# A change to a kernel

A Trainium2 kernel in Tile for eight cores. Each change is traced through the code before it is run; then its result is given, and at the end why.

## The inputs

From the reference program:

~~~python
D_MODEL = 1024
BATCH = 1
SEQ = 256
DEPTH = 2
GRID_W = 64
HEAD_DIM = 64
QUERY_BLOCK = 128
ROPE_THETA = 500000.0
ROPE_FRACTION = 4
LN_EPS = 1e-5
NA_HEADS = 4
NA_ROWS = 8
NA_COLS = 16
DIFF_HEADS = 4
DIFF_QK_DIM = 32
DIFF_V_DIM = 2 * DIFF_QK_DIM
POOL_WINDOWS = (2, 4, 8, 16)
POOL_GROUP = 64
POOL_WIDTH = len(POOL_WINDOWS) * POOL_GROUP
DIL_HEADS = 4
DIL_PATTERNS = ((128, 1), (512, 4), (2048, 16))
N_BRANCHES = 4
BRANCH_WIDTH = 256
COLS_NA = 3 * NA_HEADS * HEAD_DIM
COLS_DIFF = 2 * DIFF_HEADS * 2 * DIFF_QK_DIM + DIFF_HEADS * DIFF_V_DIM
COLS_POOL = POOL_WIDTH
COLS_DIL = len(DIL_PATTERNS) * 3 * DIL_HEADS * HEAD_DIM
COLS_GATE = N_BRANCHES * D_MODEL
IN_SPLITS = (COLS_NA, COLS_NA + COLS_DIFF, COLS_NA + COLS_DIFF + COLS_POOL,
             COLS_NA + COLS_DIFF + COLS_POOL + COLS_DIL)
IN_COLS = IN_SPLITS[-1] + COLS_GATE
N_GROUPS = 4
EXPERTS_PER_GROUP = 8
N_EXPERTS = N_GROUPS * EXPERTS_PER_GROUP
TOP_K = 2
D_EXPERT = 512
MOE_BLOCK = 128
def setup_float32(seed: int = 0) -> dict:
    key = jax.random.key(0)
    ks = jax.random.split(key, 23)
    def nrm(k, shape, scale):
        return jax.random.normal(k, shape, jnp.float32) * scale
    L = DEPTH
    return {
        'x': nrm(ks[0], (BATCH, SEQ, D_MODEL), 1.0),
        'emb_ln_g': 1.0 + nrm(ks[1], (D_MODEL,), 0.02),
        'emb_ln_b': nrm(ks[2], (D_MODEL,), 0.02),
        'w_in': nrm(ks[3], (L, D_MODEL, IN_COLS), D_MODEL ** -0.5),
        'b_gate': nrm(ks[4], (L, COLS_GATE), 0.02),
        'na_rpb': nrm(ks[5], (L, NA_HEADS, 2 * NA_ROWS - 1, 2 * NA_COLS - 1), 0.1),
        'diff_lam': nrm(ks[6], (L, 4, DIFF_QK_DIM), 0.1),
        'diff_subln_g': 1.0 + nrm(ks[7], (L, DIFF_V_DIM), 0.02),
        'pool_w': nrm(ks[8], (L, len(POOL_WINDOWS), POOL_GROUP, POOL_GROUP), POOL_GROUP ** -0.5),
        'pool_scale': 1.0 + nrm(ks[9], (L, POOL_WIDTH), 0.02),
        'w_branch': nrm(ks[10], (L, N_BRANCHES, BRANCH_WIDTH, D_MODEL), BETA * BRANCH_WIDTH ** -0.5),
        'w_out': nrm(ks[11], (L, D_MODEL, D_MODEL), BETA * D_MODEL ** -0.5),
        'ln1_g': 1.0 + nrm(ks[12], (L, D_MODEL), 0.02),
        'ln1_b': nrm(ks[13], (L, D_MODEL), 0.02),
        'router_group_w': nrm(ks[14], (L, D_MODEL, N_GROUPS), D_MODEL ** -0.5),
        'router_group_b': nrm(ks[15], (L, N_GROUPS), 0.01),
        'router_expert_w': nrm(ks[16], (L, D_MODEL, N_EXPERTS), D_MODEL ** -0.5),
        'router_expert_b': nrm(ks[17], (L, N_EXPERTS), 0.01),
        'expert_w_gate': nrm(ks[18], (L, N_EXPERTS, D_MODEL, D_EXPERT), D_MODEL ** -0.5),
        'expert_w_up': nrm(ks[19], (L, N_EXPERTS, D_MODEL, D_EXPERT), BETA * D_MODEL ** -0.5),
        'expert_w_down': nrm(ks[20], (L, N_EXPERTS, D_EXPERT, D_MODEL), BETA * D_EXPERT ** -0.5),
        'ln2_g': 1.0 + nrm(ks[21], (L, D_MODEL), 0.02),
        'ln2_b': nrm(ks[22], (L, D_MODEL), 0.02),
    }
def setup_float32(seed=0):
    import zlib
    import numpy as np
    out = dict(_drawn_inputs(seed))
    spreads = {}
    factors = {'b_gate': 8.0,
     'na_rpb': 25.1,
     'diff_lam': 8.0,
     'diff_subln_g': 29.196,
     'pool_scale': 26.596,
     'router_group_b': 47.977,
     'router_expert_b': 31.385}
    for name, (base, spread) in spreads.items():
        noise = np.random.default_rng([zlib.crc32(name.encode()), seed]).standard_normal(out[name].shape)
        drawn = base * np.exp(spread * noise) if base else spread * noise
        out[name] = jnp.asarray(drawn.astype(out[name].dtype))
    for name, factor in factors.items():
        out[name] = (out[name] * factor).astype(out[name].dtype)
    return out
def setup_inputs():
    return {k: jnp.asarray(v).astype(jnp.bfloat16) for k, v in setup_float32(0).items()}
~~~

## The kernel

This version passes the check below. Parts that the changes do not touch are left out, as marked.

~~~python
import math
import numpy as np
import ml_dtypes
from concourse import mybir
import concourse.bass as bass
BF = mybir.dt.bfloat16
F32 = mybir.dt.float32
ACT = mybir.ActivationFunctionType
OP = mybir.AluOpType
AX = mybir.AxisListType
RG = [list(range(8))]
ALPHA2 = 2.0 * (4.0 ** 0.25)
EPS = 1e-5
NEG = -1e30
L = 2
CAP = 64
ENG = (mybir.EngineType.PE, mybir.EngineType.Activation, mybir.EngineType.DVE)
SLOTS = (2, 0, 1)
def input_shard_spec():
    all8 = ("core_a", "core_b", "hbm")
    head = ("core_b", "hbm")
    return {
# ... lines 23 to 31 left out
    }
CB0 = dict(ident=(0, 128), selT=(128, 64), U=(192, 128), ONES=(320, 128), iota=(448, 64), swap=(512, 128))
N0 = 640
CB1 = dict(P12=(0, 128), P3=(128, 128), C12=(256, 256), S12=(512, 256), C3=(768, 256), S3=(1024, 256))
# ... lines 36 to 38 left out
CF = dict(nbig=(130, 1), t=(131, 1), omt=(132, 1),
          eps=(133, 1), colT=(134, 2), colO=(136, 1), teps=(157, 2), nomt=(159, 1), c123=(160, 3), scale=(144, 3), nscale=(147, 3), mhalf=(150, 1), epsp=(151, 4))
NF = 163
def _lam_init(l):
    return 0.8 - 0.6 * math.exp(-0.3 * l)
def _consts():
    b0 = np.zeros((1, 128, N0), np.float32)
    b1 = np.zeros((8, 128, N1), np.float32)
    b2 = np.zeros((8, 128, N2), np.float32)
    cf = np.zeros((8, 128, NF), np.float32)
    def put(arr, tab, c, name, val):
        o, n = tab[name]
        arr[c, :val.shape[0], o:o + n] = val.reshape(val.shape[0], n)
    eye = np.eye(128, dtype=np.float32)
    tok = np.arange(256)
    def rope_rows(dim, rot, scale_pos):
        half = rot // 2
        inv = np.exp(np.arange(half, dtype=np.float64) * (-2.0 * math.log(500000.0) / rot))
        ang = scale_pos.astype(np.float64)[:, None] * inv[None, :]
        cs, sn = np.cos(ang).T, np.sin(ang).T
        C = np.ones((dim, 256)); S = np.zeros((dim, 256)); partner = np.arange(dim)
        C[:half] = cs; C[half:rot] = cs
        S[:half] = -sn; S[half:rot] = sn
        partner[:half] = np.arange(half) + half
        partner[half:rot] = np.arange(half)
        return C, S, partner
    for c in range(8):
        t, hd = c // 4, c % 4
        put(b0, CB0, 0, "ident", eye)
        sel = np.zeros((128, 2, 32), np.float32)
        for p in range(128):
            for u in range(2):
                sel[p, u, u * 16 + p % 16] = 1
        put(b0, CB0, 0, "selT", sel)
        put(b0, CB0, 0, "swap", np.roll(eye, 64, 1))
        Cs, Ss, Ps = [], [], []
        for slot in range(3):
            if t == 0:
                C, S, partner = rope_rows(64, 16, tok)
            elif slot == 0:
                C, S, partner = np.ones((64, 256)), np.zeros((64, 256)), np.arange(64)
            else:
                c1, s1, p1 = rope_rows(32, 8, tok)
                C = np.zeros((64, 256)); S = np.zeros((64, 256))
                partner = np.concatenate([p1, p1 + 32])
                r = slice(0, 32) if slot == 1 else slice(32, 64)
                C[r] = c1; S[r] = s1
            Cs.append(C); Ss.append(S); Ps.append(partner)
        put(b1, CB1, c, "C12", np.concatenate(Cs[:2]))
        put(b1, CB1, c, "S12", np.concatenate(Ss[:2]))
        put(b1, CB1, c, "C3", np.concatenate([Cs[2], Cs[2]]))
        put(b1, CB1, c, "S3", np.concatenate([Ss[2], Ss[2]]))
        P12 = np.zeros((128, 128), np.float32)
        for s in range(2):
            for m in range(64):
                P12[s * 64 + Ps[s][m], s * 64 + m] = 1
        put(b1, CB1, c, "P12", P12)
        P3 = np.zeros((128, 128), np.float32)
        for s in range(2):
            for m in range(64):
                P3[s * 64 + Ps[2][m], s * 64 + m] = 1
        put(b1, CB1, c, "P3", P3)
        mask = np.zeros((3, 256, 256), np.float32)
        if t == 0:
            d = tok[:, None] - tok[None, :]
            mask[0][np.abs(d) > 64] = NEG
            mask[1][(d % 4) != 0] = NEG
            mask[2][(d % 16) != 0] = NEG
        else:
            col = tok % 64
            st = np.clip(col - 8, 0, 48)
            inw = (col[None, :] >= st[:, None]) & (col[None, :] < st[:, None] + 16)
            mask[0][~inw] = NEG
        put(b2, CB2, c, "mask", mask.reshape(3, 2, 128, 256).transpose(2, 0, 1, 3))
        rev = np.zeros((128, 128), np.float32)
        rev[64 * (np.arange(128) // 64) + 63 - np.arange(128) % 64, np.arange(128)] = 8.0 * t
        put(b2, CB2, c, "identb", rev)
        w = (2, 4, 8, 16)[hd]
        PM = np.zeros((256, 256), np.float32)
        for q in range(256):
            lo, hi = max(q - w // 2, 0), min(q + w - 1 - w // 2, 255)
            PM[q, lo:hi + 1] = 1.0 / (hi - lo + 1)
            PM[q, q] -= 1.0
        put(b2, CB2, c, "PM", PM.T.reshape(2, 128, 256).transpose(1, 0, 2))
        put(b0, CB0, 0, "U", np.triu(np.ones((128, 128), np.float32), 1))
        put(b0, CB0, 0, "ONES", np.ones((128, 128), np.float32))
        put(b0, CB0, 0, "iota", np.tile(np.arange(64, dtype=np.float32), (128, 1)))
        pp = np.arange(128)
        one = np.ones((128, 1), np.float32)
        sc = np.float32(64 ** -0.5)
        sc = np.array([[sc, sc, sc] if t == 0 else [sc, 32 ** -0.5, 32 ** -0.5]], np.float32)
        put(cf, CF, c, "scale", one * sc)
        put(cf, CF, c, "nscale", -one * sc)
        put(cf, CF, c, "mhalf", one * -0.5)
        put(cf, CF, c, "epsp", one * np.array([[0, EPS, 0, 4 * EPS]], np.float32))
        put(cf, CF, c, "nbig", one * (NEG if t else 0.0))
        put(cf, CF, c, "t", one * t)
        put(cf, CF, c, "omt", one * (1 - t))
        low = (pp >= 64).astype(np.float32)[:, None]
        put(cf, CF, c, "teps", one * np.array([[t / 64.0, EPS if t else 1.0]], np.float32))
        put(cf, CF, c, "eps", np.where((low > 0) & (t == 1), EPS, 1.0).astype(np.float32))
        put(cf, CF, c, "colT", np.concatenate([low * t * (1 - _lam_init(l)) for l in range(L)], 1))
        put(cf, CF, c, "colO", 1 - low * t)
        put(cf, CF, c, "nomt", one * (t - 1))
        put(cf, CF, c, "c123", one * np.array([[1 - t, 1 - t, t]], np.float32))
    return b0[0].astype(ml_dtypes.bfloat16), b1.astype(ml_dtypes.bfloat16), b2.astype(ml_dtypes.bfloat16), cf
def kernel(tc, ins, outs):
    nc = tc.nc
    out = outs[0]
    V, S, G, T = nc.vector, nc.scalar, nc.gpsimd, nc.tensor
    b0, b1, b2, cf = _consts()
    pp = np.arange(128)
    blk = (((pp[:, None] % 32) == (pp[None, :] % 32)) / 1024.0).astype(np.float32)
    d0 = nc.inline_tensor(b0, name="cst0")
    d4 = nc.inline_tensor(blk, name="cst4")
    d1 = nc.inline_tensor(b1, name="cst1")
    d2 = nc.inline_tensor(b2, name="cst2")
    d3 = nc.inline_tensor(cf, name="cst3")
    with tc.sbuf_pool(name="c", bufs=1) as cp, tc.sbuf_pool(name="w", bufs=1) as wp, \
            tc.sbuf_pool(name="a", bufs=1) as ap_, tc.psum_pool(name="ps", bufs=1) as ps:
        nbank = [0]
        def pk(i, dt=F32):
            nbank[0] += 1
            return ps.tile([128, 512 if dt == F32 else 1024], dt, name=f"k{i}_{nbank[0]}", tag=f"k{i}", bufs=1)
        def warm(kb, n, w=512):
            t = pk(kb)
            for _ in range(n):
                T.matmul(t[:, 0:w], cst0[:, 0:128], cst0[:, 0:w], start=True, stop=True)
        cnt = [0]
        def sb(shape, dt, tag, bufs=1):
            cnt[0] += 1
            return ap_.tile(shape, dt, name=f"{tag}_{cnt[0]}", tag=tag, bufs=bufs)
        xt = cp.tile([128, 256], BF, name="xt")
        nc.sync.dma_start(out=xt[:], in_=bass.AP(ins["x"], 0, [[256, 4], [1024, 32], [1, 256]]))
        BLK = cp.tile([128, 128], F32, name="BLK")
        nc.scalar.dma_start(out=BLK[:], in_=d4[:, :])
        lng = cp.tile([128, 3, 2, 2, 256], BF, name="lng")
        for k, nm in enumerate(("emb_ln_g", "emb_ln_b")):
            nc.scalar.dma_start(out=lng[:, 0, 0, k], in_=bass.AP(ins[nm], 0, [[256, 4], [0, 32], [1, 256]]))
        cst0 = cp.tile([128, N0], BF, name="cst0s")
# ... lines 179 to 181 left out
        cst3 = cp.tile([128, NF], F32, name="cst3s")
        nc.sync.dma_start(out=cst3[:], in_=d3[bass.ds(pid, 1)].rearrange("o p f -> (o p) f"))
        def F(name, i=0, n=None):
            o, w = CF[name]
            return cst3[:, o + i:o + i + (n or 1)]
        def B0(name):
            o, w = CB0[name]
            return cst0[:, o:o + w]
        paced, pending, window = [], [], [4]
        def wdma(out, in_):
            if pending:
                o, i = pending.pop(0)
                nc.sync.dma_start(out=o, in_=i)
            d = nc.sync.dma_start(out=out, in_=in_)
            if len(paced) >= window[0]:
                tc.add_manual_dep(d.ins, paced[-window[0]].ins.name,
                                  mybir.DependencyInfo(mybir.DependencyClass.Sync, mybir.DependencyReason.DATA),
                                  reason="pace")
            paced.append(d)
        w_in = ins["w_in"]
        def load_att(l, between=None):
            watt = wp.tile([128, 8, 640], BF, name=f"watt{l}", tag="watt", bufs=1)
# ... lines 204 to 211 left out
            for i in (6, 7, 0, 3, 1, 4, 2, 5, 8):
                if i == 0 and between:
                    between()
                a, b = cols[i]
# ... lines 216 to 220 left out
        def within(x, hi):
            return nc.s_assert_within(x, 0, hi, skip_runtime_bounds_check_because="index math")
# ... lines 223 to 226 left out
        def load_gate(l):
            wg = wp.tile([128, 8, 2, 256], BF, name=f"wgt{l}", tag="wgt", bufs=1)
# ... lines 229 to 232 left out
            wb = wp.tile([128, 4, 256], BF, name=f"wbr{l}", tag="wbr", bufs=1)
# ... lines 234 to 236 left out
            wo = wp.tile([128, 2, 1024], BF, name=f"wo{l}", tag="wo", bufs=1)
# ... lines 238 to 240 left out
        def load_experts(l):
            for e in range(4):
                exps[l, e] = (wp.tile([128, 8, 512], BF, name=f"eg{l}{e}", tag="eg", bufs=4),
                              wp.tile([128, 8, 512], BF, name=f"eu{l}{e}", tag="eu", bufs=4),
                              wp.tile([128, 4, 1024], BF, name=f"ed{l}{e}", tag="ed", bufs=4))
            order = [(e, q, i) for e in range(4) for q in range(4) for i in (0, 1)]
            order += [(e, q, 2) for p in (0, 2) for q in range(4) for e in (p, p + 1)]
            for e, q, i in order:
                nm = ("expert_w_gate", "expert_w_up", "expert_w_down")[i]
                kk = 4 if i == 2 else 8
                src = ins[nm][l, e].rearrange("(k p) c -> p k c", p=128)
                s = slice(q * kk // 4, (q + 1) * kk // 4)
                wdma(out=exps[l, e][i][:, s, :], in_=src[:, s, :])
        cst1 = cp.tile([128, N1], BF, name="cst1s")
        watt = [load_att(0, lambda: wdma(cst1[:], d1[bass.ds(pid, 1)].rearrange("o p f -> (o p) f"))), None]
        def B1(name):
            o, w = CB1[name]
            return cst1[:, o:o + w]
        rows = cp.tile([42, 128], BF, name="rows")
        G.memset(rows[:], 0.0)
        cst2 = cp.tile([128, N2], BF, name="cst2s")
        wdma(cst2[:], d2[bass.ds(pid, 1)].rearrange("o p f -> (o p) f"))
        def load_rows(start):
            for l in range(L):
                for half in range(2):
                    r0 = l * 4 + half * 2
                    start(out=rows[r0:r0 + 2, :], in_=ins["b_gate"][l].rearrange("(c p) -> c p", p=128)[bass.ds(broff[half], 2), :])
            start(out=rows[8:10, 64:128], in_=ins["diff_subln_g"][:, :])
            start(out=rows[10:26, :], in_=ins["ln1_g"].rearrange("l (k p) -> (l k) p", p=128))
            start(out=rows[26:42, :], in_=ins["ln1_b"].rearrange("l (k p) -> (l k) p", p=128))
        def B2(name):
            o, w = CB2[name]
            return cst2[:, o:o + w]
        ident = B0("ident")
        pid_t = nc.vector.partition_id()
        t4 = nc.s_assert_within(pid_t // 4 * 4, 0, 4, skip_runtime_bounds_check_because="index math")
        nab = cp.tile([128, 2, L, 256], BF, name="nab")
        dlam = cp.tile([128, L, 4, 32], BF, name="dlam")
        pwr = cp.tile([64, L, 64], BF, name="pwr")
        psr = cp.tile([64, L, 64], BF, name="psr")
        rw = cp.tile([128, L, 8, 36], BF, name="rw")
        rb = cp.tile([32, L, 36], BF, name="rb")
        def attn_params(l, start):
            for r in range(4):
                start(
                    out=nab[64 * (r % 2):64 * (r % 2) + 64, r // 2, l].rearrange("p (a b) -> p a b", a=4),
                    in_=bass.AP(ins["na_rpb"], l * 465 + (7 - r) * 31 - 48, [[1, 64], [31, 4], [1, 64]]))
            if l == 0:
                start(out=dlam[:], in_=bass.AP(ins["diff_lam"], 0, [[0, 128], [1, L * 128]]))
                start(out=pwr[:], in_=ins["pool_w"].rearrange("l o c e -> c (l o) e"))
                start(out=psr[:], in_=bass.AP(ins["pool_scale"], 0, [[0, 64], [1, L * 64]]))
        def mlp_params(l, start):
            start(out=rw[:, l, :, 0:4], in_=ins["router_group_w"][l].rearrange("(k p) c -> p k c", p=128))
            start(out=rw[:, l, :, 4:36], in_=ins["router_expert_w"][l].rearrange("(k p) c -> p k c", p=128))
            start(out=rb[:, l, 0:4], in_=bass.AP(ins["router_group_b"], l * 4, [[0, 32], [1, 4]]))
            start(out=rb[:, l, 4:36], in_=bass.AP(ins["router_expert_b"], l * 32, [[0, 32], [1, 32]]))
            for i, nm in enumerate(("ln1", "ln2")):
                for k, gb_ in enumerate("gb"):
                    start(out=lng[:, 1 + i, l, k], in_=bass.AP(ins[f"{nm}_{gb_}"], l * 1024, [[256, 4], [0, 32], [1, 256]]))
        def later(out, in_):
            pending.append((out, in_))
# ... lines 302 to 313 left out
        def derive():
            lt = cp.tile([128, 4, 32], F32, name="lt")
            dl4 = dlam[:].rearrange("p l (a b) d -> p (l a) b d", b=2)
            G.tensor_mul(lt[:], dl4[:, :, 0, :], dl4[:, :, 1, :])
            ls = cp.tile([128, 4], F32, name="ls")
            V.reduce_sum(ls[:], lt[:], axis=AX.X)
            le = cp.tile([128, 4], F32, name="le")
            S.activation(le[:], ls[:], ACT.Exp)
            coef = cp.tile([128, L, 5], F32, name="coef")
            G.memset(coef[:], 1.0)
            for l in range(L):
                lam = cp.tile([128, 1], F32, name=f"lam{l}")
                G.tensor_sub(lam[:], le[:, 2 * l + 1:2 * l + 2], le[:, 2 * l:2 * l + 1])
                G.tensor_scalar(lam[:], lam[:], -_lam_init(l), F("t"), OP.add, OP.mult)
                G.tensor_copy(coef[:, l, 4:5], lam[:])
                G.tensor_copy(coef[:, l, 1:4], F("c123", 0, 3))
            pw = cp.tile([64, L, 64], BF, name="pw")
            G.tensor_mul(pwr[:], pwr[:], psr[:])
            G.tensor_scalar(pw[:], pwr[:], F("omt")[0:64], None, OP.mult)
            return coef, pw
        def derive_rows():
            pb = pk(4, BF)
            T.transpose(pb[:, 0:42], rows[:, :], ident[0:42, 0:42])
            gb = cp.tile([128, 8], F32, name="gb")
            V.tensor_scalar(gb[:], pb[:, 0:8], 0.5, None, OP.mult)
            gl = cp.tile([128, 32], F32, name="gl")
            V.tensor_copy(gl[:], pb[:, 10:42])
            gsub = cp.tile([128, 2], F32, name="gsub")
            V.tensor_mul(gsub[:], pb[:, 8:10], F("colT", 0, 2))
            V.tensor_scalar(gsub[:], gsub[:], F("colO"), None, OP.add)
            return gb, gl, gsub
        def router_tables(l):
            wf = sb([128, 8, 36], F32, "wf")
            g8 = gl[:, l * 8:l * 8 + 8].unsqueeze(2).broadcast_to([128, 8, 36])
            V.scalar_tensor_tensor(wf[:], rw[:, l], -1.0, g8, OP.mult, OP.mult)
            wh = sb([128, 2, 8, 36], BF, "wh")
            V.tensor_copy(wh[:, 0], wf[:])
            V.tensor_sub(wh[:, 1], wf[:], wh[:, 0])
            bB = sb([128, 8, 32], BF, "bB")
            V.tensor_copy(bB[:], gl[:, 16 + l * 8:24 + l * 8].unsqueeze(2).broadcast_to([128, 8, 32]))
            pg = pk(6)
            for i in range(2):
                for kc in range(8):
                    T.matmul(pg[0:32, 0:36], B0("ONES")[:, 0:32], wh[:, i, kc, :], start=(i == 0 and kc == 0), stop=(i == 1 and kc == 7))
            for kc in range(8):
                T.matmul(pg[0:32, 64:100], bB[:, kc, :], rw[:, l, kc, :], start=(kc == 0), stop=(kc == 7))
            gs = sb([32, 2, 36], F32, "gs")
            V.tensor_copy(gs[:, 0], pg[0:32, 0:36])
            V.tensor_add(gs[:, 1], pg[0:32, 64:100], rb[:, l, :])
            return wh, gs
        def layer_norm(v, st, eps, i, li, kb, mid=None, late=None):
# ... lines 365 to 369 left out
            if mid:
                mid()
            warm(6, 3, 256)
            V.tensor_add(mv[:, 0:2], pst[:, 0:2], F("epsp", 2 * eps, 2))
            V.scalar_tensor_tensor(mv[:, 2:3], mv[:, 0:1], mv[:, 0:1], mv[:, 1:2], OP.mult, OP.subtract, reverse1=True)
            G.tensor_tensor(mv[:, 3:4], mv[:, 2:3], F("mhalf"), OP.pow)
            x1 = sb([128, 256], F32, "x1")
            V.scalar_tensor_tensor(x1[:], v[:], mv[:, 0:1], lng[:, i, li, 0, :], OP.subtract, OP.mult)
            if late:
                late()
            hb = sb([128, 256], BF, "hb", 2)
            V.scalar_tensor_tensor(hb[:], x1[:], mv[:, 3:4], lng[:, i, li, 1, :], OP.mult, OP.add)
            def full():
                h32 = sb([128, 256], F32, "h32", 2)
                V.scalar_tensor_tensor(h32[:], x1[:], mv[:, 3:4], lng[:, i, li, 1, :], OP.mult, OP.add)
                return h32
            return hb, mv, full
        def exchange(dst, src, **kw):
            with tc.collective(replica_groups=RG, shared_outs=[dst], sems=1) as cc:
                inc = cc.remote_dma_broadcast_einops(dst, src, remote_sem=cc.sems[0], **kw)
                cc.wait_inc(cc.sems[0], inc, acquire=[dst])
        def gather_hT(hb):
            tp = pk(6, BF)
            for cc_ in range(2):
                T.transpose(tp[:, cc_ * 128:cc_ * 128 + 128], hb[:, cc_ * 128:cc_ * 128 + 128], ident)
            hTl = sb([128, 256], BF, "hTl", 2)
            V.tensor_copy(hTl[:], tp[:, 0:256])
            hT = sb([128, 8, 256], BF, "hall")
            exchange(hT[:], hTl[:], repeat="R p f -> S p R f")
            return hT
        def reduce_tokens(part, h32, tag, fill=None):
            rec = sb([128, 2, 1024], BF, tag, 1)
            exchange(rec[:].rearrange("p u f -> p (u f)"), part[:].rearrange("p u f -> p (u f)"),
                     rearrange="R (S t) f -> S (R t) f")
            if fill:
                fill()
            pv = pk(5)
            sel = B0("selT").rearrange("p (u m) -> p u m", u=2)
            for u in range(2):
                for j in range(4):
                    T.matmul(pv[32 * j:32 * j + 32, 0:256], sel[:, u, :], rec[:, u, j * 256:(j + 1) * 256],
                             start=(u == 0), stop=(u == 1), tile_position=(0, 32 * j))
            v = sb([128, 256], F32, "v")
            st = sb([128, 2], F32, "st", 2)
            V.scalar_tensor_tensor(v[:], h32[:], ALPHA2, pv[:, 0:256], OP.mult, OP.add, accum_out=st[:, 0:1])
            return v, st
        with tc.manual_schedule(engines={mybir.EngineType.PE, mybir.EngineType.Activation, mybir.EngineType.DVE}):
# ... lines 417 to 422 left out
            for l in range(L):
                W = watt[l]
                wg, wb, wo = gates_w[l]
                def mov(kc):
                    j, c2 = kc // 2, kc % 2
                    return hT[:, :, c2 * 128 + j * 32:c2 * 128 + j * 32 + 32]
                mk = B2("mask").rearrange("p (s n) -> p s n", s=3)
                sS = [pk(0), pk(1), pk(2)]
                def masks():
                    for sl in range(3):
                        T.matmul(sS[sl][:], ident, mk[:, sl, :], start=True, stop=False)
                    for q in range(2):
                        T.matmul(sS[0][:, q * 256:q * 256 + 256], B2("identb"), nab[:, q, l, :], start=False, stop=False)
                if l > 0:
                    masks()
                    warm(3, 6)
                else:
                    warm(3, 8)
                hTv = sb([128, 4, 2, 256], BF, "xs")
                for c2 in range(2):
# ... lines 443 to 455 left out
                def two(x):
                    return x.unsqueeze(1).broadcast_to([128, 2, 256])
                def project(blk, dst):
                    for kc in range(8):
                        T.matmul(dst, W[:, kc, blk * 128:blk * 128 + 128], mov(kc), start=(kc == 0), stop=(kc == 7))
                def values(t2):
                    for kc in range(8):
                        T.matmul(pvv[:, t2 * 256:t2 * 256 + 256], hTv[:, kc // 2, kc % 2, t2 * 128:t2 * 128 + 128],
                                 W[:, kc, 384:640], start=(kc == 0), stop=(kc == 7))
                project(2, p3[:, 0:256])
                S.copy(raw[:, 512:768], p3[:, 0:256])
                project(0, p12[:, 0:256])
                T.matmul(p3[:, 256:512], B1("P3"), raw[:, 512:768], start=True, stop=True)
# ... lines 469 to 471 left out
                project(1, p12[:, 256:512])
                S.copy(raw[:, 0:512], p12[:])
                V.tensor_mul(qa[:], raw[:, 0:512].rearrange("p (a n) -> p a n", a=2), two(B1("C12")))
                values(0)
# ... lines 476 to 478 left out
                sh = pk(4)
                T.matmul(sh[:, 0:256], B0("swap"), qk3[:], start=True, stop=True)
                S.copy(k3s[:], sh[0:64, 0:256])
                values(1)
                S.copy(vv[:].rearrange("p t s d -> p (t s d)"), pvv[:])
                if l == 0:
                    masks()
                def score(sl, q):
                    d = sS[sl][:, q * 256:q * 256 + 256]
                    if sl < 2:
                        pr_ = slice(64 * sl, 64 * sl + 64)
                        T.matmul(d, qk12[pr_, 0, q * 128:q * 128 + 128], qk12[pr_, 1, :], start=False, stop=(q == 1))
                    else:
                        T.matmul(d, qk3[0:64, q * 128:q * 128 + 128], k3s[:], start=False, stop=(q == 1))
                for q in range(2):
# ... lines 494 to 500 left out
                E = sb([128, 2, 3, 256], BF, "E")
# ... lines 502 to 512 left out
                for sl in SLOTS:
                    V.reduce_max(mx[:, :, sl], sS[sl][:].rearrange("p (q n) -> p q n", q=2), axis=AX.X)
                    V.tensor_scalar(nb[:, :, sl], mx[:, :, sl], F("nscale", sl), None, OP.mult)
                    for q in range(2):
                        S.activation(E[:, q, sl, :], sS[sl][:, q * 256:q * 256 + 256], ACT.Exp, bias=nb[:, q, sl:sl + 1],
                                     scale=F("scale", sl), accum_out=den[:, q, sl:sl + 1])
                V.tensor_reduce(nbm[:], nb[:], op=OP.min, axis=AX.X)
                V.tensor_sub(dd[:], nb[:], nbm[:].unsqueeze(2).broadcast_to([128, 2, 3]))
                S.activation(ex[:].rearrange("p q s -> p (q s)"), dd[:].rearrange("p q s -> p (q s)"), ACT.Exp, scale=F("nomt"))
                V.tensor_copy(dlt[:], sh[0:64, 256:512])
                if l == 0:
                    coef, pw = derive()
                pgs = [pk(5), pk(6)]
                def gate(half, ch):
                    for kc in range(8):
                        T.matmul(pgs[half][:, ch * 256:ch * 256 + 256], wg[:, kc, half, ch * 128:ch * 128 + 128], mov(kc), start=(kc == 0), stop=(kc == 7))
                po = pk(3)
                pts = {}
                def flip(sl, kb):
                    tp = pk(kb, BF)
                    for q in range(2):
                        for kc in range(2):
                            T.transpose(tp[:, kc * 256 + q * 128:kc * 256 + q * 128 + 128], E[:, q, sl, kc * 128:kc * 128 + 128], ident)
                    pt = sb([128, 2, 256], BF, "pt", 3)
                    if sl != SLOTS[2]:
                        V.tensor_copy(pt[:].rearrange("p a n -> p (a n)"), tp[:, 0:512])
                    else:
                        S.copy(pt[:, 0, :], tp[:, 0:256])
                        V.tensor_copy(pt[:, 1, :], tp[:, 256:512])
                    pts[sl] = pt
                def attend(sl):
                    for q in range(2):
                        for kc in range(2):
                            T.matmul(po[:, q * 256 + sl * 64:q * 256 + sl * 64 + 64], pts[sl][:, kc, q * 128:q * 128 + 128],
                                     vv[:, kc, sl, :], start=(sl == SLOTS[0] and q == 0 and kc == 0), stop=(sl == SLOTS[2] and kc == 1 and q == 1))
                gate(0, 0)
                gate(0, 1)
                pl_ = pk(4)
                plo = sb([128, 2, 64], F32, "plo")
                for q in range(2):
                    T.matmul(pl_[:, q * 64:q * 64 + 64], dlt[:, q * 128:q * 128 + 128], pw[:, l, :], start=True, stop=True)
                S.copy(plo[:].rearrange("p q d -> p (q d)"), pl_[:, 0:128])
                flip(SLOTS[0], 7)
                gate(1, 0)
                flip(SLOTS[1], 4)
                attend(SLOTS[0])
                gate(1, 1)
                V.tensor_mul(ec[:, :, 0:3], ex[:], coef[:, l, 0:3].unsqueeze(1).broadcast_to([128, 2, 3]))
                V.tensor_mul(ec[:, :, 3:5], ex[:, :, 1:3], coef[:, l, 3:5].unsqueeze(1).broadcast_to([128, 2, 2]))
                flip(SLOTS[2], 7)
                attend(SLOTS[1])
                for q in range(2):
                    V.scalar_tensor_tensor(dd[:, q], den[:, q], F("omt"), ex[:, q], OP.mult, OP.mult, accum_out=ds_[:, q:q + 1])
                for q in range(2):
                    V.tensor_scalar(rr[:, q], den[:, q], F("t"), ds_[:, q:q + 1], OP.mult, OP.add)
                V.reciprocal(rr[:], rr[:])
                V.tensor_mul(ww[:, :, 3:5], rr[:, :, 1:3], ec[:, :, 3:5])
                V.tensor_mul(ww[:, :, 0:3], rr[:], ec[:, :, 0:3])
# ... lines 571 to 579 left out
                for q in range(2):
                    V.scalar_tensor_tensor(oB[:, q], p4[:, q, 2, :], ww[:, q, 4:5], plo[:, q], OP.mult, OP.add)
                for q in range(2):
                    V.scalar_tensor_tensor(oB[:, q], p4[:, q, 1, :], ww[:, q, 3:4], oB[:, q], OP.mult, OP.add)
                for q in range(2):
                    V.scalar_tensor_tensor(osq[:, q], oB[:, q], 1.0, oB[:, q], OP.mult, OP.mult, accum_out=ms[:, q, 0:1])
                V.tensor_scalar(ms[:, :, 1], ms[:, :, 0], F("teps", 0), F("teps", 1), OP.mult, OP.add)
                G.tensor_tensor(ms[:, :, 0], ms[:, :, 1], F("mhalf").broadcast_to([128, 2]), OP.pow)
                for q in range(2):
                    V.scalar_tensor_tensor(oA[:, q], p4[:, q, 1, :], ww[:, q, 1:2], oA[:, q], OP.mult, OP.add)
                for q in range(2):
                    V.scalar_tensor_tensor(yt2[:, q, 0, :], p4[:, q, 2, :], ww[:, q, 2:3], oA[:, q], OP.mult, OP.add)
                V.tensor_mul(yt2[:, :, 1, :], oB[:], ms[:, :, 0:1].broadcast_to([128, 2, 64]))
                if l == 0:
                    gb, gl, gsub = derive_rows()
                warm(7, 10 if l else 6)
                tp = pk(4, BF)
                for q in range(2):
                    T.transpose(tp[:, q * 128:q * 128 + 128], yt2[:, q].rearrange("p h d -> p (h d)"), ident)
                yT = sb([128, 256], BF, "yT", 2)
                V.tensor_scalar(yT[:], tp[:, 0:256], gsub[:, l:l + 1], None, OP.mult)
                warm(7, 10)
                yall = sb([128, 8, 256], BF, "ye")
                exchange(yall[:], yT[:], repeat="R p f -> S p R f")
                th = sb([128, 2, 512], BF, "th")
                for half in range(2):
                    for ch in range(2):
                        S.activation(th[:, half, ch * 256:ch * 256 + 256], pgs[half][:, ch * 256:ch * 256 + 256], ACT.Tanh,
                                     bias=gb[:, l * 4 + half * 2 + ch:l * 4 + half * 2 + ch + 1], scale=0.5)
                V.tensor_scalar(th[:], th[:], 1.0, None, OP.add)
                pj = [pk(0), pk(1)]
                ymine = sb([128, 2, 3, 256], BF, "E")[:].rearrange("p a b n -> p (a b) n")[:, 0:4, :]
# ... lines 612 to 619 left out
                mg = sb([128, 2, 512], BF, "mg")
                pjb = sb([128, 512], BF, "pjb")
                S.copy(pjb[:], pj[1][:])
                V.tensor_mul(mg[:, 0], th[:, 0], pj[0][:])
                V.tensor_mul(mg[:, 1], th[:, 1], pjb[:])
                mrg = sb([128, 2, 256], BF, "mrg")
                for ch in range(2):
                    V.tensor_add(mrg[:, ch].rearrange("p (u r w) -> p r u w", u=2, r=8),
                                 mg[:, 0, ch * 256:ch * 256 + 256].rearrange("p (r u w) -> p r u w", r=8, u=2),
                                 mg[:, 1, ch * 256:ch * 256 + 256].rearrange("p (r u w) -> p r u w", r=8, u=2))
                warm(5, 5)
                mixp = sb([128, 2, 1024], BF, "yp")
                for u in range(2):
                    for hf in range(2):
                        px = pk((2, 3, 7, 4)[u * 2 + hf])
                        for ch in range(2):
                            T.matmul(px[:], mrg[:, ch, u * 128:u * 128 + 128], wo[:, ch, hf * 512:hf * 512 + 512],
                                     start=(ch == 0), stop=(ch == 1))
                        (S.copy if hf == 0 else V.tensor_copy)(mixp[:, u, hf * 512:hf * 512 + 512], px[:])
                tabs = []
                v, st = reduce_tokens(mixp, h32, "yr", fill=lambda: (warm(1, 5), tabs.append(router_tables(l))))
                wh, gs = tabs[0]
                vh = sb([128, 2, 256], BF, "vh")
                tpv = pk(0, BF)
                vT = sb([128, 4, 128], BF, "vT")
                pl = pk(1)
                def split_hi():
                    S.copy(vh[:, 0], v[:])
                def split_lo():
                    V.tensor_sub(vh[:, 1], v[:], vh[:, 0])
                hb, mv, full = layer_norm(v, st, 1, 1, l, 7, mid=split_hi, late=split_lo)
                hall = sb([128, 4, 2, 256], BF, "hall")
                exchange(hall[:].rearrange("p j u c -> p (j u c)"), hb[:], repeat="R (w t) c -> S (R t) (w c)", sizes=dict(w=8))
                for i in range(2):
                    for c2 in range(2):
                        T.transpose(tpv[:, (i * 2 + c2) * 128:(i * 2 + c2) * 128 + 128], vh[:, i, c2 * 128:c2 * 128 + 128], ident)
                S.copy(vT[:].rearrange("p a n -> p (a n)"), tpv[:, 0:512])
                warm(6, 2, 256)
                k = 0
                for iv, iw in ((0, 0), (0, 1), (1, 0)):
                    for kc in range(8):
                        j, c2 = kc // 2, kc % 2
                        T.matmul(pl[0:32, 0:36], vT[:, iv * 2 + c2, j * 32:j * 32 + 32], wh[:, iw, kc, :], start=(k == 0), stop=(k == 23))
                        k += 1
                lg = sb([32, 36], F32, "lg")
                sm = sb([32, 32], F32, "sm", 2)
                V.tensor_scalar(mv[:, 4:5], mv[:, 3:4], 1.0, None, OP.mult)
                V.scalar_tensor_tensor(lg[:], gs[:, 0], mv[0:32, 0:1], pl[0:32, 0:36], OP.mult, OP.subtract)
                V.scalar_tensor_tensor(lg[:], lg[:], mv[0:32, 4:5], gs[:, 1], OP.mult, OP.add)
                V.reduce_max(sm[:, 0:1], lg[:, 0:4], axis=AX.X)
                V.tensor_scalar(sm[:, 4:8], lg[:, 0:4], sm[:, 0:1], NEG, OP.is_lt, OP.mult)
                em = sb([32, 32], F32, "em")
                V.tensor_add(em[:].rearrange("p (g e) -> p g e", g=4), lg[:, 4:36].rearrange("p (g e) -> p g e", g=4),
                             sm[:, 4:8].unsqueeze(2).broadcast_to([32, 4, 8]))
                V.max(sm[:, 8:16], em[:])
                V.tensor_scalar(sm[:, 16:17], sm[:, 8:9], -1.0, None, OP.mult)
                ee = sb([32, 32], F32, "ee")
                S.activation(ee[:], em[:], ACT.Exp, bias=sm[:, 16:17])
                V.tensor_scalar(sm[:, 1:2], sm[:, 0:1], -1.0, None, OP.mult)
                eg4 = sb([32, 4], F32, "eg4")
                S.activation(eg4[:], lg[:, 0:4], ACT.Exp, bias=sm[:, 1:2], accum_out=sm[:, 2:3])
                eg = sb([32, 32], F32, "egm")
                V.scalar_tensor_tensor(eg[:], em[:], sm[:, 9:10], ee[:], OP.is_ge, OP.mult, accum_out=sm[:, 17:18])
                V.tensor_mul(sm[:, 18:19], sm[:, 17:18], sm[:, 2:3])
                V.reciprocal(sm[:, 19:20], sm[:, 18:19])
                gg = sb([32, 32], F32, "gg", 2)
                V.tensor_scalar(gg[:], eg[:], sm[:, 19:20], None, OP.mult)
                gr = sb([128, 2, 4], F32, "gr")
                exchange(gr[:].rearrange("p u e -> p (u e)"), gg[:], rearrange="R (u t) (S e) -> S (R t) (u e)", sizes=dict(u=2, e=4))
                h32 = full()
                grf = gr[:].rearrange("p u e -> p (u e)")
                warm(6, 8, 256)
                mk8 = sb([128, 8], BF, "mk8")
                V.tensor_scalar(mk8[:], grf, 0.0, None, OP.is_gt)
                pc = pk(2)
                T.matmul(pc[:, 0:8], B0("U"), mk8[:], start=True, stop=False)
                T.matmul(pc[:, 4:8], B0("ONES"), mk8[:, 0:4], start=False, stop=True)
                po8 = sb([128, 8], F32, "po8")
                V.tensor_scalar(po8[:], mk8[:], -10000.0, 10000.0, OP.mult, OP.add)
                pob = sb([128, 8], BF, "pob")
                V.tensor_add(pob[:], po8[:], pc[:, 0:8])
                T.matmul(pc[:, 8:12], B0("ONES"), mk8[:, 0:4], start=True, stop=False)
                T.matmul(pc[:, 8:12], B0("ONES"), mk8[:, 4:8], start=False, stop=True)
                yp = sb([128, 2, 1024], BF, "yp")
                grb = grf.unsqueeze(2).broadcast_to([128, 8, 64])
                over = []
                def routed(p):
                    first = p == 0
                    sel = sb([128, 2, 256], BF, "sel")
                    if first:
                        warm(6, 8, 256)
                        rank = pob
                    else:
                        rank = sb([128, 8], BF, "rank")
                        V.tensor_scalar(rank[:], pob[:], -64.0 * p, None, OP.add)
                    gsel = sb([128, 2, 256], BF, "gsel")
                    for u in range(2):
                        V.tensor_tensor(sel[:, u].rearrange("p (e s) -> p e s", s=64), B0("iota").unsqueeze(1).broadcast_to([128, 4, 64]),
                                        rank[:, u * 4:u * 4 + 4].unsqueeze(2).broadcast_to([128, 4, 64]), OP.is_equal)
                    (G if first else V).tensor_mul(gsel[:].rearrange("p u (e s) -> p (u e) s", s=64),
                                                   sel[:].rearrange("p u (e s) -> p (u e) s", s=64), grb)
                    xs = sb([128, 8, 256], BF, "xs")
                    for k2 in range(4):
                        px = pk((3, 4, 5, 7)[k2])
                        for i in range(2):
                            for u in range(2):
                                T.matmul(px[:, i * 256:i * 256 + 256], hall[:, k2, u, i * 128:i * 128 + 128], sel[:, u, :],
                                         start=(u == 0), stop=(u == 1))
                        (S.copy if k2 % 2 == 0 else V.tensor_copy)(xs[:, 2 * k2:2 * k2 + 2, :].rearrange("p a n -> p (a n)"), px[:])
                    if first:
                        cnt_ = sb([1, 1], F32, "cnt")
                        cni = sb([1, 1], mybir.dt.int32, "cni", 2)
                        V.reduce_max(cnt_[:], pc[0:1, 8:12], axis=AX.X)
                        V.tensor_copy(cni[:], cnt_[:])
                        over.append(cni)
                    def up(e):
                        eg_, eu_, ed_ = exps[l, e]
                        pgu = pk(e)
                        for kc in range(8):
                            for i, wt in enumerate((eg_, eu_)):
                                for m in range(4):
                                    T.matmul(pgu[:, i * 256 + m * 64:i * 256 + m * 64 + 64], wt[:, kc, m * 128:m * 128 + 128],
                                             xs[:, kc, e * 64:e * 64 + 64], start=(kc == 0 and i == 0 and m == 0),
                                             stop=(kc == 7 and i == 1 and m == 3), skip_group_check=True)
                        tg = sb([128, 256], F32, "tg", 2)
                        S.activation(tg[:], pgu[:, 0:256], ACT.Tanh, scale=0.5)
                        p1 = sb([128, 256], F32, "p1", 2)
                        V.scalar_tensor_tensor(p1[:], tg[:], 1.0, pgu[:, 0:256], OP.add, OP.mult)
                        hh = sb([128, 4, 64], BF, "hh", 4)
                        V.tensor_mul(hh[:].rearrange("p a n -> p (a n)"), p1[:], pgu[:, 256:512])
                        return hh
                    ye = sb([128, 2, 1024], BF, "ye")
                    def down(pr2, hx):
                        for hf in range(2):
                            py = pk(4 + hf + 2 * pr2)
                            for m in range(4):
                                for i in range(2):
                                    T.matmul(py[64 * i:64 * i + 64, :], hx[i][:, m, :], exps[l, 2 * pr2 + i][2][:, m, hf * 512:hf * 512 + 512],
                                             start=(m == 0), stop=(m == 3), tile_position=(0, 64 * i))
                            S.copy(ye[:, pr2, hf * 512:hf * 512 + 256], py[:, 0:256])
                            V.tensor_copy(ye[:, pr2, hf * 512 + 256:hf * 512 + 512], py[:, 256:512])
                    hx = [up(0), up(1), up(2)]
                    tp = pk(6, BF)
                    for pr2 in range(2):
                        for u in range(2):
                            T.transpose(tp[:, (pr2 * 2 + u) * 128:(pr2 * 2 + u) * 128 + 128], gsel[:, u, pr2 * 128:pr2 * 128 + 128], ident)
                    gsT = sb([128, 2, 2, 128], BF, "gsT")
                    S.copy(gsT[:].rearrange("p a b n -> p (a b n)"), tp[:, 0:512])
                    hx.append(up(3))
                    down(0, hx[0:2])
                    down(1, hx[2:4])
                    for u in range(2):
                        for hf in range(2):
                            px = pk(u * 2 + hf)
                            for pr2 in range(2):
                                T.matmul(px[:], gsT[:, pr2, u, :], ye[:, pr2, hf * 512:hf * 512 + 512], start=(pr2 == 0), stop=(pr2 == 1))
                            d = yp[:, u, hf * 512:hf * 512 + 512]
                            if first:
                                (S.copy if hf == 0 else V.tensor_copy)(d, px[:])
                            else:
                                V.tensor_add(d, d, px[:])
                routed(0)
                most = nc.values_load(over[0][0:1, 0:1], engines=ENG, min_val=0, max_val=256,
                                      skip_runtime_bounds_check_because="a count of 256 tokens")
                with tc.If(most > CAP):
                    for p in range(1, 4):
                        routed(p)
                v, st = reduce_tokens(yp, h32, "yr", fill=lambda: warm(7, 3, 256))
                hb, mv, full = layer_norm(v, st, 1, 2, l, 4)
                if l + 1 < L:
                    hT = gather_hT(hb)
                    h32 = full()
            fin = sb([128, 4, 2, 256], BF, "hall")
            exchange(fin[:].rearrange("p j u c -> p (j u c)"), hb[:], repeat="R (w t) c -> S (R t) (w c)", sizes=dict(w=8))
            for u in range(2):
                nc.sync.dma_start(out=bass.AP(out, u * 16 * 1024, [[32 * 1024, 8], [1024, 16], [256, 4], [1, 256]]), in_=fin[:, :, u, :])
~~~

## The check

Each version is built for the chip and then run in the instruction-level simulator with its race detector on. The run must end, and the outputs must be finite and agree with the reference within bounds. A version can fail by a data race, a semaphore race, a deadlock, NaN or inf, wrong values, a read of memory that it has not written, or a refusal by the build. The simulator fills memory that was never written with NaN and refuses most reads of bytes that still belong to an earlier tile. Tile gives a tile its slot at its first write; tiles of one tag take their slots in the order in which the code first writes them, while other ready work may be reordered; a deadlock over slots is found when the kernel is built.

## Change 1, to the kernel above

~~~diff
--- before.py
+++ after.py
@@ -120,7 +120,7 @@
             PM[q, lo:hi + 1] = 1.0 / (hi - lo + 1)
             PM[q, q] -= 1.0
         put(b2, CB2, c, "PM", PM.T.reshape(2, 128, 256).transpose(1, 0, 2))
-        put(b0, CB0, 0, "U", np.triu(np.ones((128, 128), np.float32), 1))
+        put(b0, CB0, 0, "U", np.triu(np.ones((128, 128), np.float32), 1) - 512 * eye)
         put(b0, CB0, 0, "ONES", np.ones((128, 128), np.float32))
         put(b0, CB0, 0, "iota", np.tile(np.arange(64, dtype=np.float32), (128, 1)))
         pp = np.arange(128)
@@ -635,7 +635,11 @@
                         for ch in range(2):
                             T.matmul(px[:], mrg[:, ch, u * 128:u * 128 + 128], wo[:, ch, hf * 512:hf * 512 + 512],
                                      start=(ch == 0), stop=(ch == 1))
-                        (S.copy if hf == 0 else V.tensor_copy)(mixp[:, u, hf * 512:hf * 512 + 512], px[:])
+                        if u * 2 + hf == 3:
+                            S.copy(mixp[:, u, 512:768], px[:, 0:256])
+                            V.tensor_copy(mixp[:, u, 768:1024], px[:, 256:512])
+                        else:
+                            (S.copy if hf == 0 else V.tensor_copy)(mixp[:, u, hf * 512:hf * 512 + 512], px[:])
                 tabs = []
                 v, st = reduce_tokens(mixp, h32, "yr", fill=lambda: (warm(1, 5), tabs.append(router_tables(l))))
                 wh, gs = tabs[0]
@@ -668,54 +672,46 @@
                 V.scalar_tensor_tensor(lg[:], lg[:], mv[0:32, 4:5], gs[:, 1], OP.mult, OP.add)
                 V.reduce_max(sm[:, 0:1], lg[:, 0:4], axis=AX.X)
                 V.tensor_scalar(sm[:, 4:8], lg[:, 0:4], sm[:, 0:1], NEG, OP.is_lt, OP.mult)
+                V.tensor_scalar(sm[:, 1:2], sm[:, 0:1], -1.0, None, OP.mult)
                 em = sb([32, 32], F32, "em")
                 V.tensor_add(em[:].rearrange("p (g e) -> p g e", g=4), lg[:, 4:36].rearrange("p (g e) -> p g e", g=4),
                              sm[:, 4:8].unsqueeze(2).broadcast_to([32, 4, 8]))
                 V.max(sm[:, 8:16], em[:])
                 V.tensor_scalar(sm[:, 16:17], sm[:, 8:9], -1.0, None, OP.mult)
                 ee = sb([32, 32], F32, "ee")
-                S.activation(ee[:], em[:], ACT.Exp, bias=sm[:, 16:17])
-                V.tensor_scalar(sm[:, 1:2], sm[:, 0:1], -1.0, None, OP.mult)
                 eg4 = sb([32, 4], F32, "eg4")
                 S.activation(eg4[:], lg[:, 0:4], ACT.Exp, bias=sm[:, 1:2], accum_out=sm[:, 2:3])
+                S.activation(ee[:], em[:], ACT.Exp, bias=sm[:, 16:17])
+                V.reciprocal(sm[:, 18:19], sm[:, 2:3])
                 eg = sb([32, 32], F32, "egm")
                 V.scalar_tensor_tensor(eg[:], em[:], sm[:, 9:10], ee[:], OP.is_ge, OP.mult, accum_out=sm[:, 17:18])
-                V.tensor_mul(sm[:, 18:19], sm[:, 17:18], sm[:, 2:3])
-                V.reciprocal(sm[:, 19:20], sm[:, 18:19])
                 gg = sb([32, 32], F32, "gg", 2)
-                V.tensor_scalar(gg[:], eg[:], sm[:, 19:20], None, OP.mult)
+                V.reciprocal(sm[:, 19:20], sm[:, 17:18])
+                V.tensor_scalar(gg[:], eg[:], sm[:, 19:20], sm[:, 18:19], OP.mult, OP.mult)
                 gr = sb([128, 2, 4], F32, "gr")
                 exchange(gr[:].rearrange("p u e -> p (u e)"), gg[:], rearrange="R (u t) (S e) -> S (R t) (u e)", sizes=dict(u=2, e=4))
                 h32 = full()
                 grf = gr[:].rearrange("p u e -> p (u e)")
-                warm(6, 8, 256)
+                warm(6, 12)
                 mk8 = sb([128, 8], BF, "mk8")
                 V.tensor_scalar(mk8[:], grf, 0.0, None, OP.is_gt)
                 pc = pk(2)
                 T.matmul(pc[:, 0:8], B0("U"), mk8[:], start=True, stop=False)
                 T.matmul(pc[:, 4:8], B0("ONES"), mk8[:, 0:4], start=False, stop=True)
-                po8 = sb([128, 8], F32, "po8")
-                V.tensor_scalar(po8[:], mk8[:], -10000.0, 10000.0, OP.mult, OP.add)
-                pob = sb([128, 8], BF, "pob")
-                V.tensor_add(pob[:], po8[:], pc[:, 0:8])
                 T.matmul(pc[:, 8:12], B0("ONES"), mk8[:, 0:4], start=True, stop=False)
                 T.matmul(pc[:, 8:12], B0("ONES"), mk8[:, 4:8], start=False, stop=True)
                 yp = sb([128, 2, 1024], BF, "yp")
                 grb = grf.unsqueeze(2).broadcast_to([128, 8, 64])
                 over = []
+                pob = sb([128, 8], F32, "pob")
                 def routed(p):
                     first = p == 0
                     sel = sb([128, 2, 256], BF, "sel")
-                    if first:
-                        warm(6, 8, 256)
-                        rank = pob
-                    else:
-                        rank = sb([128, 8], BF, "rank")
-                        V.tensor_scalar(rank[:], pob[:], -64.0 * p, None, OP.add)
                     gsel = sb([128, 2, 256], BF, "gsel")
                     for u in range(2):
-                        V.tensor_tensor(sel[:, u].rearrange("p (e s) -> p e s", s=64), B0("iota").unsqueeze(1).broadcast_to([128, 4, 64]),
-                                        rank[:, u * 4:u * 4 + 4].unsqueeze(2).broadcast_to([128, 4, 64]), OP.is_equal)
+                        V.scalar_tensor_tensor(sel[:, u].rearrange("p (e s) -> p e s", s=64),
+                                               (pc if first else pob)[:, u * 4:u * 4 + 4].unsqueeze(2).broadcast_to([128, 4, 64]), 512.0 - 64 * p,
+                                               B0("iota").unsqueeze(1).broadcast_to([128, 4, 64]), OP.add, OP.is_equal)
                     (G if first else V).tensor_mul(gsel[:].rearrange("p u (e s) -> p (u e) s", s=64),
                                                    sel[:].rearrange("p u (e s) -> p (u e) s", s=64), grb)
                     xs = sb([128, 8, 256], BF, "xs")
@@ -727,6 +723,7 @@
                                          start=(u == 0), stop=(u == 1))
                         (S.copy if k2 % 2 == 0 else V.tensor_copy)(xs[:, 2 * k2:2 * k2 + 2, :].rearrange("p a n -> p (a n)"), px[:])
                     if first:
+                        V.tensor_copy(pob[:], pc[:, 0:8])
                         cnt_ = sb([1, 1], F32, "cnt")
                         cni = sb([1, 1], mybir.dt.int32, "cni", 2)
                         V.reduce_max(cnt_[:], pc[0:1, 8:12], axis=AX.X)
@@ -774,7 +771,10 @@
                             for pr2 in range(2):
                                 T.matmul(px[:], gsT[:, pr2, u, :], ye[:, pr2, hf * 512:hf * 512 + 512], start=(pr2 == 0), stop=(pr2 == 1))
                             d = yp[:, u, hf * 512:hf * 512 + 512]
-                            if first:
+                            if first and u * 2 + hf == 3:
+                                S.copy(d[:, 0:256], px[:, 0:256])
+                                V.tensor_copy(d[:, 256:512], px[:, 256:512])
+                            elif first:
                                 (S.copy if hf == 0 else V.tensor_copy)(d, px[:])
                             else:
                                 V.tensor_add(d, d, px[:])
~~~

### Trace

1. The hunks in order.
   - `_consts`: "U" gets -512 on its diagonal (cst0, bf16).
   - Mix output: the fourth quarter (bank k4) leaves by two half copies, one on ScalarE and one on VectorE.
   - Router: `sm[:, 1:2]` is computed earlier, the two Exp activations swap, and two reciprocals replace multiply plus reciprocal (sm columns 1, 2, 17, 18, 19).
   - `warm(6, 12)` at width 512 replaces `warm(6, 8, 256)`. `po8` goes, and `pob` becomes F32 and is written later.
   - `routed`: the `rank` tile and its warm go. `sel` comes from one `scalar_tensor_tensor` reading `pc` (bank k2), or `pob` for p > 0.
   - `V.tensor_copy(pob[:], pc[:, 0:8])` is added after the xs copies.
   - Expert combine: the last quarter (bank k3) is split between two engines when `first`.

2. What does the new U give? A matmul computes lhsT.T @ rhs. U[k, m] is 1 for k < m and -512 for k = m, so pc[m, c] = (number of selected rows before m) - 512 * mk8[m, c]. -512 is a power of two, exact in bf16, and mk8 holds 0 or 1. Columns 4:8 get the column totals of 0:4 from ONES, as before. For row 0 selected in column 0, pc = -512. For a row with 40 selected before it and itself selected, pc = -472. For an unselected row with 40 before it, pc = 40. All are exact in fp32.

3. Does the comparison choose the same slots? `(pc + (512.0 - 64 * p)) == iota`, iota 0..63.
   - p = 0: selected rows give their rank, 0..255, and only ranks below 64 match. Unselected rows give at least 512 and never match.
   - p = 1: the selected row of rank 70 gives 6.
   - p = 3, the last: added constant 320. Ranks 192..255 give 0..63, lower ranks are negative, and unselected rows give at least 320.
   This equals the old `pob - 64p`, where unselected rows carried 10000. The old rounding of 10000 + rank to bf16 never mattered, and the new F32 `pob` does no rounding.

4. Does anything else use U? The only printed `B0("U")` is the pc matmul. `warm` streams cst0[:, 0:512], which covers U's columns 192:320, into tiles that nobody reads, and -512 is finite. `warm(6, 12)` reads columns up to 512 of 640 and writes all 512 of k6, within one bank. Parts of `_consts` were left out around the column tables, but the printed table gives U as (192, 128).

5. Are pc[:, 0:8] still intact when read? Formerly VectorE read them before `T.matmul(pc[:, 8:12], ..., start=True, ...)`. Now that matmul comes first and clears the bits of the whole 2 KiB bank. The Trainium skill's PSUM page says that only bits are cleared, and bytes that the matmul does not write keep their data, readable by VectorE. Nothing without `start` later touches columns 0:8 of this tile: the second ONES matmul goes to 8:12, whose bits the first one set. So 0:8 keep their ranks and 8:12 hold the totals.

6. Can the DVE read collide with PE writes in bank k2? All four pc matmuls precede the two sel instructions in the code, and Tile orders any same-bank pair of two engines within a tensor. The DVE waits until both groups have ended; that costs time only. The next PE writer of k2 is `pk(e)` with e = 2 in `up(2)`, a new tile of tag k2 with bufs=1. It waits for the release of pc, whose last readers are sel (u = 0, 1), the pob copy and `V.reduce_max(cnt_[:], pc[0:1, 8:12], ...)`.

7. Could that wait close a cycle? PE order: xs matmuls into 3, 4, 5, 7, then up(0) on k0, up(1) on k1, up(2) on k2. DVE order: sel, two xs copies, pob copy, reduce_max, cni copy, then the p1 of up(0). The pc readers need only the xs matmuls' results and earlier work, which PE issues before up(2). The DVE never needs up(2) before releasing pc. No cycle.

8. Is the new instruction legal? in0 is PSUM fp32 viewed [128, 4, 64] with a step of 0 in the last dim, the scalar is an immediate, and in1 is the SBUF iota broadcast. That is one tensor input from PSUM, the most VectorE may take. The output is bf16 in SBUF, so PSUM's write-dtype rule is not involved. Partitions start at 0 on all operands. The engine computes in fp32, so the equality is exact.

9. Who writes `pob` before the If body reads it? `V.tensor_copy(pob[:], pc[:, 0:8])` under `if first`, within `routed(0)`, traced before `tc.If`. The readers for p = 1..3 use all eight columns, all written. `pc` is not touched for p > 0. `pob` has its own tag, 32 bytes per partition; `po8` and `rank` leave, so space does not grow. Layer 1's pob waits for layer 0's If readers, which come earlier on the same engine.

10. Router columns. `sm[:, 1:2]` needs `sm[:, 0:1]`, written two lines above by `reduce_max`. `V.max` writes 8:16 only, so column 1 survives. Column 2 comes from eg4's `accum_out`, and `V.reciprocal(sm[:, 18:19], sm[:, 2:3])` follows it with an ACT-to-DVE dependency on tracked bytes. Column 17 is the accumulated top-2 sum, and `sm[:, 19:20]` is its reciprocal. `gg = eg * s19 * s18` equals eg / (s17 * s2). Both sums contain exp(0), about 1, so neither reciprocal is infinite. The two pointer scalars are both F32, as one instruction needs. Could rounding flip `gr > 0`? Only for weights near underflow, whose contribution is nil.

11. The split copies. Mix: S takes px[:, 0:256] to mixp columns 512:768, V takes 256:512 to 768:1024, disjoint and complete. Two engines reading one bank at once would be a collision, but Tile serialises the same-bank pair, as it must for `down`'s two halves of py. Combine: `d` is yp[:, 1, 512:1024], with halves 0:256 and 256:512 of it; px is k3, and both reads are serialised the same way. For p > 0 the `V.tensor_add(d, d, px[:])` branch remains and reads all of d after both writers. Both exchanges depend on every writer of mixp and yp.

12. Removed blocks. The warm inside `routed` had no readers. Dropping `po8` drops only a DVE dependency on mk8, while sel still depends on mk8 through the pc matmuls. gsel on GpSimd reads sel and `grf` from SBUF and is unchanged; it never sees PSUM.

13. Weighing: no fault was found. The riskiest new access is the read of pc[:, 0:8] after a later `start=True` in the same bank; it is closed by bits-only clearing and by the absence of any later accumulate onto those columns. The forecast is that the version passes.

Verdict before the run: it passes the check (chance of passing: 90 in 100).

### Result

The version passed the check.

## Why change 1 passed

A near version deadlocked:

~~~text
concourse.bass_interp.DeadlockException: Deadlock detected!
Tile eg10_271 (needed by I-283, InstDMACopy from kernel.py::195) is waiting for a slot of tag 'eg' of pool 'w' (bufs=4); all of that tag's slots are held by eg00_170, eg01_173, eg02_176, eg03_179.
Tile eu10_272 (needed by I-284, InstDMACopy from kernel.py::195) is waiting for a slot of tag 'eu' of pool 'w' (bufs=4); all of that tag's slots are held by eu00_171, eu01_174, eu02_177, eu03_180.
Tile k2_47_1050 (needed by I-1051, InstMatmult from kernel.py::734) is waiting for a slot of tag 'k2' of pool 'ps' (bufs=1); all of that tag's slots are held by k2_40_867.
[cut]
~~~

From that version to this one:

~~~diff
--- before.py
+++ after.py
@@ -683,8 +683,10 @@
                 S.activation(eg4[:], lg[:, 0:4], ACT.Exp, bias=sm[:, 1:2], accum_out=sm[:, 2:3])
                 S.activation(ee[:], em[:], ACT.Exp, bias=sm[:, 16:17])
+                V.reciprocal(sm[:, 18:19], sm[:, 2:3])
                 eg = sb([32, 32], F32, "egm")
                 V.scalar_tensor_tensor(eg[:], em[:], sm[:, 9:10], ee[:], OP.is_ge, OP.mult, accum_out=sm[:, 17:18])
                 gg = sb([32, 32], F32, "gg", 2)
-                V.tensor_scalar(gg[:], eg[:], sm[:, 17:18], sm[:, 2:3], OP.divide, OP.divide)
+                V.reciprocal(sm[:, 19:20], sm[:, 17:18])
+                V.tensor_scalar(gg[:], eg[:], sm[:, 19:20], sm[:, 18:19], OP.mult, OP.mult)
                 gr = sb([128, 2, 4], F32, "gr")
                 exchange(gr[:].rearrange("p u e -> p (u e)"), gg[:], rearrange="R (u t) (S e) -> S (R t) (u e)", sizes=dict(u=2, e=4))
@@ -702,4 +704,5 @@
                 grb = grf.unsqueeze(2).broadcast_to([128, 8, 64])
                 over = []
+                pob = sb([128, 8], F32, "pob")
                 def routed(p):
                     first = p == 0
@@ -708,5 +711,5 @@
                     for u in range(2):
                         V.scalar_tensor_tensor(sel[:, u].rearrange("p (e s) -> p e s", s=64),
-                                               pc[:, u * 4:u * 4 + 4].unsqueeze(2).broadcast_to([128, 4, 64]), 512.0 - 64 * p,
+                                               (pc if first else pob)[:, u * 4:u * 4 + 4].unsqueeze(2).broadcast_to([128, 4, 64]), 512.0 - 64 * p,
                                                B0("iota").unsqueeze(1).broadcast_to([128, 4, 64]), OP.add, OP.is_equal)
                     (G if first else V).tensor_mul(gsel[:].rearrange("p u (e s) -> p (u e) s", s=64),
@@ -721,4 +724,5 @@
                         (S.copy if k2 % 2 == 0 else V.tensor_copy)(xs[:, 2 * k2:2 * k2 + 2, :].rearrange("p a n -> p (a n)"), px[:])
                     if first:
+                        V.tensor_copy(pob[:], pc[:, 0:8])
                         cnt_ = sb([1, 1], F32, "cnt")
                         cni = sb([1, 1], mybir.dt.int32, "cni", 2)
~~~

The place most likely to break was the lifetime of `pc = pk(2)`. Tag `k2` has `bufs=1`, and `up(2)` in `routed(0)` needs that slot through `pgu = pk(e)`.

In the near version `sel` read `pc` in every pass, including the passes `range(1, 4)` under `tc.If(most > CAP)`. `pc` could then be released only after those reads. They stand behind `routed(0)`, whose `up(2)` waits for the slot, so the wait closes on itself.

The message names the pair: `k2_47` waits while `k2_40` holds the slot. Counting `pk` calls confirms it. If `pc` is 40, the four `px` tiles are 41 to 44, `up(0)` takes 45, `up(1)` 46 and `up(2)` 47. The `eg10` and `eu10` lines are likely a consequence: layer 1's loads wait for layer 0's expert tiles, which the stalled matmuls never finish with.

This version adds `V.tensor_copy(pob[:], pc[:, 0:8])` under `if first`, and `(pc if first else pob)` sends later passes to SBUF. The last `pc` readers, that copy and `reduce_max`, precede `up(2)`.

The rule, a slot is held until the last use of its tile, for `pc` here a read, comes from the message and the code. The near version yields no program, so nothing reaches a chip.

The trace in hindsight. Steps 6, 7 and 9 decided it: step 6 lists every reader of `pc`, step 7 puts them before `up(2)`, and step 9 notes `pc` is untouched for p > 0. One sentence of step 4 is false: no line of `_consts` is left out, and the gap before it, lines 36 to 38, lies among the module-level column tables. The slip does not touch the verdict, and the other steps hold.

Recounted: rank 70 at p = 1 gives 70 - 512 + 448 = 6; the constant at p = 3 is 512 - 192 = 320; mix bank index 3 is k4, and the combine bank is k3.

Step 13 ranked the read after a later `start=True` as riskiest; the near run shows the slot's lifetime was the sharper edge. The pass settles, in the simulator only, the doubt over bits-only clearing and the split copies. Step 4 speaks only for the printed uses of U, since lines of `kernel` are left out.

To carry over. When a change lets a later pass or an `If` arm read a single-buffered PSUM tile, list all readers of that tile and check that the last one comes before the next tile of the same tag is first written.
